# A change to a kernel

A Trainium2 kernel in Tile. Each change is traced through the code before it is run; then its result is given, and at the end why.

## The inputs

From the reference program:

~~~python
D_MODEL = 2048
BATCH = 1
SEQ = 256
DEPTH = 2
MLSTM_HEADS = 4
MLSTM_V_DIM = D_MODEL // (2 * MLSTM_HEADS)
MLSTM_QK_DIM = MLSTM_V_DIM // 2
MLSTM_CHUNK = 64
CONV_WIDTH = 4
HEAD_DIM = 64
ATTN_HEADS = D_MODEL // (2 * HEAD_DIM)
KV_HEADS = 4
WINDOW = 128
ATTN_BLOCK = WINDOW
D_FF = 4 * D_MODEL
NORM_EPS = 1e-6
N_MOD = 6
MLSTM_QK_W = MLSTM_HEADS * MLSTM_QK_DIM
MLSTM_V_W = MLSTM_HEADS * MLSTM_V_DIM
ATTN_Q_W = ATTN_HEADS * HEAD_DIM
ATTN_KV_W = KV_HEADS * HEAD_DIM
D_MIX = MLSTM_V_W + ATTN_Q_W
IN_SIZES = (MLSTM_QK_W, MLSTM_QK_W, MLSTM_V_W, MLSTM_V_W, MLSTM_HEADS, MLSTM_HEADS, ATTN_Q_W, ATTN_KV_W, ATTN_KV_W)
D_IN = sum(IN_SIZES)
N_A_LAYERS = DEPTH // 2
N_B_LAYERS = DEPTH - N_A_LAYERS
S5_WIDTH = D_MODEL
S5_GROUP = 16
S5_GROUPS = S5_WIDTH // S5_GROUP
S5_STATE = 64
DT_MIN = 1e-3
DT_MAX = 1e-1
FOX_HEAD_DIM = 128
FOX_HEADS = D_MODEL // FOX_HEAD_DIM
FOX_WIDTH = FOX_HEADS * FOX_HEAD_DIM
Q_BLOCK = 128
RMS_EPS = 1e-6
NEG_INF = -1e30
def setup_inputs(seed=0):
    out = dict(first_inputs(seed))
    for name, value in second_inputs(seed + 1).items():
        if name != "x":
            out[name + "_2"] = value
    return out
def setup_inputs(seed=0):
    import zlib
    import numpy as np
    out = dict(_drawn_inputs(seed))
    spreads = {}
    factors = {'conv_b': 8.0,
     'b_i': 8.0,
     'g_mlstm_head': 3.274,
     'norm_post_2': 3.005,
     's5_a_re_2': 8.0,
     's5_b_glu_2': 8.0,
     'kv_norm_2': 4.75}
    for name, (base, spread) in spreads.items():
        noise = np.random.default_rng([zlib.crc32(name.encode()), seed]).standard_normal(out[name].shape)
        drawn = base * np.exp(spread * noise) if base else spread * noise
        out[name] = jnp.asarray(drawn.astype(out[name].dtype))
    for name, factor in factors.items():
        out[name] = (out[name] * factor).astype(out[name].dtype)
    return out
~~~

## The kernel

This version passes the check below. Parts that the changes do not touch are left out, as marked.

~~~python
from collections import deque
from contextlib import ExitStack
import concourse.bass as bass
import concourse.tile as tile
from concourse import mybir
from concourse._compat import with_exitstack
F32 = mybir.dt.float32
F32R = mybir.dt.float32r
AF = mybir.ActivationFunctionType
ALU = mybir.AluOpType
AX = mybir.AxisListType
D = 2048
# ... lines 13 to 25 left out
    if len(shape) == 4:
        return v.rearrange("p (a b c) -> p a b c", b=shape[2], c=shape[3])
    if len(shape) == 5:
        return v.rearrange("p (a b c d) -> p a b c d", b=shape[2], c=shape[3], d=shape[4])
    return v
def flat(a):
    return a.rearrange("p a b -> p (a b)")
class Net:
    def __init__(self, ctx, tc, A, plan):
        self.ctx, self.tc, self.nc, self.A = ctx, tc, tc.nc, A
        self.plan = [it + (j,) for it in plan for j in range(2)]
        pool = lambda name, bufs, **k: ctx.enter_context(tc.tile_pool(name=name, bufs=bufs, **k))
        PS = dict(space=bass.MemoryType.PSUM)
        self.p_const = pool("const", 1)
        self.p_raw = pool("raw", RAW_BUFS)
        self.p_w = pool("w", W_BUFS)
        self.p_slot = pool("slot", N_SLOT)
        self.p_mid = pool("mid", N_MID)
        self.p_tab = pool("tab", 3)
        self.p_st = pool("st", 2)
        self.p_cols = pool("cols", 4)
        self.p_dram = pool("dram", 1, space=bass.MemoryType.DRAM)
        self.ps_g = pool("ps_g", 4, **PS)
        self.ps_m = pool("ps_m", 4, **PS)
        self.yctx = None
        self.y_pool()
        self.ident = self.const("ident", [128, 128])
        self.onesw = self.const_set("onesw", [128, 256], 1.0)
        self.mhalf = self.const_set("mhalf", [128, 16], -0.5)
        self.dma_at = 0
        self.proc_at = 0
        self.raws = deque()
        self.halves = deque()
        self.made = 0
        self.used = 0
        self.slack = 1
        self.later = []
        self.ada_pend = deque()
# ... lines 64 to 69 stand in the diff
            self.yctx.close()
        self.yctx = self.ctx.enter_context(ExitStack())
        self.p_y = self.yctx.enter_context(
            self.tc.tile_pool(name="h" if h else "y", bufs=1 if h else 4, reuse_waits="tile"))
    def const(self, name, shape):
        t = self.p_const.tile(shape, F32, name=name, tag=name)
        self.nc.sync.dma_start(out=t, in_=self.A[name])
        return t
    def const_set(self, name, shape, v):
        t = self.p_const.tile(shape, F32, name=name, tag=name)
        self.nc.gpsimd.memset(t, v)
        return t
    def slot(self, shape, dt=F32, name="s", pool=None):
        n = 1
        for s in shape[1:]:
            n *= s
        assert n <= SLOT, shape
        pool = pool or self.p_slot
        t = pool.tile([128, SLOT], dt, name=name, tag="slot")
        return shaped(t[:, :n], shape)
    def wide(self, name, pool=None):
        ts = [self.slot([128, 1024], name=name, pool=pool) for _ in range(2)]
        return lambda n: ts[n // 2][:, (n % 2) * 512:(n % 2) * 512 + 512]
    def mid(self, w=512, name="mid", shape=None):
        t = self.p_mid.tile([128, 512], F32, name=name, tag="mid")
        return shaped(t[:, :w], shape) if shape else t[:, :w]
    def bank(self, name="pm"):
        return self.ps_m.tile([128, 512], F32, name=name, tag="pm")
    def gbank(self):
        return self.ps_g.tile([128, 512], F32, name="pg", tag="pg")
    def stat(self, w, name):
        return self.p_st.tile([128, w], F32, name=name, tag=name)
    def load_x(self, src=None):
        src = src or self.dx
        self.x = [self.wide("x") for _ in range(2)]
        for t in range(2):
            for h in range(2):
                pair = self.x[t]
# ... lines 108 to 117 left out
            if it[0] == "w" and self.made + 1 > self.used + W_BUFS - self.slack:
                break
            self.load_to(self.proc_at + RAW_BUFS)
            raw = self.raws.popleft()
            if it[0] == "w":
                self.split(raw)
            else:
                self.ada_block(it, raw)
            self.proc_at += 1
        self.load_to(self.proc_at + RAW_BUFS)
    def load_to(self, n):
        while self.dma_at < min(n, len(self.plan)):
            it = self.plan[self.dma_at]
            r = self.p_raw.tile([128, 1024], F32, name="raw", tag="raw")
            j = it[4]
            self.nc.sync.dma_start(out=r, in_=self.A[it[1]][it[2], it[3]][:, j * 1024:(j + 1) * 1024])
            self.raws.append(r)
            self.dma_at += 1
    def split(self, raw):
        nc = self.nc
        wh = self.p_w.tile([128, 1024], F32R, name="wh", tag="wh")
        wl = self.p_w.tile([128, 1024], F32R, name="wl", tag="wl")
        nc.scalar.activation(out=wh, in_=raw, func=AF.Copy)
        nc.vector.tensor_sub(wl, raw, wh.bitcast(F32))
        self.halves.append((wh, wl))
        self.made += 1
    def take(self):
        if not self.halves:
            self.pump()
        return self.halves.popleft()
    def done(self):
        self.tick()
        now, self.later = self.later, []
        for d, fn in now:
            if d <= 0:
                fn()
            else:
                self.later.append((d - 1, fn))
# ... lines 156 to 162 stand in the diff
                    break
                except StopIteration:
                    q.popleft()
    def defer(self, d, fn):
        self.later.append((d, fn))
    def drain(self, q=None):
        q = self.bg if q is None else q
        while q:
            for _ in q.popleft():
                pass
    def ada_setup(self):
        nc = self.nc
        c = self.const("c_col", [128, KT])
        self.bada = self.const("bada_col", [128, 2, 6, KT])
        self.gpre = self.const("gpre_col", [128, 2, 2, KT])
        th = self.stat(KT, "cth")
        nc.scalar.activation(out=th, in_=c, func=AF.Tanh, scale=0.5)
        self.cact = self.p_const.tile([128, KT], F32, name="cact", tag="cact")
        nc.vector.scalar_tensor_tensor(out=self.cact, in0=th, scalar=1.0, in1=c, op0=ALU.add, op1=ALU.mult)
        nc.vector.tensor_scalar(out=self.cact, in0=self.cact, scalar1=0.5, scalar2=None, op0=ALU.mult)
    def ada_block(self, it, raw):
        nc = self.nc
        _, name, n, kb, h = it
        if kb == 0 and h == 0:
            while len(self.ada_pend) >= 2:
                self.ada_run()
            self.ada_acc = self.mid(name="acc")
        acc = self.ada_acc
        for j in range(2):
            s = raw[:, j * 512:(j + 1) * 512]
            i = kb * 4 + h * 2 + j
            c = self.cact[:, i:i + 1]
            if i == 0:
                nc.vector.tensor_scalar(out=acc, in0=s, scalar1=c, scalar2=None, op0=ALU.mult)
            else:
                nc.vector.scalar_tensor_tensor(out=acc, in0=s, scalar=c, in1=acc, op0=ALU.mult, op1=ALU.add)
        if kb == 3 and h == 1:
            self.ada_pend.append((int(name[-1]), n // 4, n % 4, acc))
# ... lines 201 to 209 left out
        ps = self.bank()
# ... lines 211 to 251 left out
    def new_xt(self, n=KT):
        return ([self.slot([128, 4, 256], F32R, name="xh") for _ in range(n // 4)],
                [self.slot([128, 4, 256], F32R, name="xl") for _ in range(n // 4)])
    def modulate(self, src, hi, lo, gain=None, shift=None):
# ... lines 256 to 260 left out
        if shift is None:
            for m in range(4):
                g = gain[:, m:m + 1]
                nc.scalar.activation(out=hi[:, m], in_=src[:, m], func=AF.Copy, scale=g)
# ... lines 265 to 269 left out
        for a in range(0, 4, n):
            f = self.mid(n * w, "hf", [128, n, w])
            for m in range(n):
                g, h = gain[:, a + m:a + m + 1], shift[:, a + m:a + m + 1]
                if m % 2:
                    nc.scalar.activation(out=f[:, m], in_=src[:, a + m], func=AF.Identity, scale=g, bias=h)
# ... lines 276 to 281 left out
        ps = self.bank("tp")
# ... lines 283 to 307 left out
        nc.tensor.matmul(ps, lhsT=x[0][:, s], rhs=wh, start=start, stop=False)
        nc.tensor.matmul(ps, lhsT=x[0][:, s], rhs=wl, start=False, stop=False)
        nc.tensor.matmul(ps, lhsT=x[1][:, s], rhs=wh, start=False, stop=stop)
    def mm_feat(self, ps, x, wh, wl, start, stop):
        nc = self.nc
        nc.tensor.matmul(ps, lhsT=wh, rhs=x[0], start=start, stop=False)
        nc.tensor.matmul(ps, lhsT=wh, rhs=x[1], start=False, stop=False)
        nc.tensor.matmul(ps, lhsT=wl, rhs=x[0], start=False, stop=stop)
    def g_tok(self, xt, kts, head=None, tail=None):
        ps = [self.gbank() for _ in range(2)]
# ... lines 318 to 326 left out
        if head:
            ws = [self.take() for _ in range(a)]
# ... lines 329 to 339 left out
        if tail:
            ws = [self.take() for _ in range(nh - b)]
# ... lines 342 to 348 left out
    def g_feat(self, xt, kts):
        ps = [self.gbank() for _ in range(2)]
# ... lines 351 to 378 left out
        ps = self.gbank()
# ... lines 380 to 404 left out
    def scaled(self, t, r, st):
        sc = []
        for n in range(4):
            v = self.mid(name="sc")
            self.nc.scalar.activation(out=v, in_=self.x[t](n), func=AF.Copy, scale=r)
            sc.append(v)
        st["sc", t] = sc
    def finish(self, st, last, spec, y_of):
# ... lines 413 to 417 left out
        ps = last(tail)
# ... lines 419 to 424 left out
        self.rows_to_xt(lambda b: st["sc", 0][b], xt, 0, 4, spec)
        y_of(1, ps[1])
        self.tile_tail(1, st, spec)
        return xt, lambda: self.rows_to_xt(lambda b: st["sc", 1][b], xt, 1, 4, spec)
    def out_proj(self, xt, kts, gg, spec):
        nc = self.nc
        st = dict(ys=[self.wide("y", self.p_y) for _ in range(2)], ssq=[self.stat(4, f"ossq{t}") for t in range(2)])
# ... lines 432 to 453 left out
    def mlp(self, l, xt, hook, spec):
        nc = self.nc
        st = dict(ys=[self.wide("ya", self.p_y) for _ in range(2)], ssq=[self.stat(4, f"ossq{t}") for t in range(2)])
# ... lines 457 to 496 left out
    def start(self):
        self.load_x(self.A["x"])
        self.dx = self.A["x"]
        self.ada_setup()
        self.mixer_consts()
        self.fox_consts()
        self.s5_consts()
        keep = [self.slot([128, 4, 256], name="xn") for _ in range(4)]
        st = {}
        for t in range(2):
            ss = self.stat(4, f"x2{t}")
            for n in range(4):
                self.square(self.x[t](n), ss[:, n:n + 1])
            s = self.stat(1, "x2s")
            self.nc.vector.tensor_reduce(out=s, in_=ss, axis=AX.X, op=ALU.add)
            self.scaled(t, self.rs(s, D), st)
            self.rows_to_xt(lambda b: st["sc", t][b], None, t, 4, dict(keep=keep))
        xt = self.new_xt()
        key = ("col", 0, 0)
        def built(b):
            c = self.ada_state[key]
            s = slice(b * 4, b * 4 + 4)
            self.modulate(keep[b], xt[0][b], xt[1][b], c[:, 1, s], c[:, 0, s])
        self.on_scale = built
        self.pump()
        self.ada_flush()
        self.on_scale = None
        return xt
    def mixer_consts(self):
        self.mask = self.const("cmask", [128, 128])
        self.sinks = self.p_const.tile([128, 2, 16], F32, name="sinks", tag="sinks")
        self.nc.sync.dma_start(out=self.sinks, in_=self.A["sinks"].to_broadcast([128, 2, 16]))
        self.gbias = self.const("gbias", [64, 2])
        self.convw = self.const("convw", [128, 2, 8, 5])
        self.gattn = self.const("gattn", [128, 2, 8])
    def attn_gen(self, l, qT, kT, va, ha):
        nc = self.nc
        mx = self.p_st.tile([128, 2, 16], F32, name="mx", tag="mx")
        den = self.p_st.tile([128, 2, 16], F32, name="den", tag="den")
        heads = [(8 * m + 4 * e + a, m, a, 64 * e) for m in range(2) for e in range(2) for a in range(4)]
        st, tabs = {}, {}
# ... lines 538 to 544 stand in the diff
            tab = tabs.pop(i)
            ps = self.bank("sc")
            q = qT[m][p0:p0 + 64, j]
            nc.tensor.matmul(ps[:, 0:128], lhsT=q[:, 0:128], rhs=kT[p0:p0 + 64, m, 0:128], start=True, stop=True)
            nc.tensor.matmul(ps[:, 128:384], lhsT=q[:, 128:256], rhs=kT[p0:p0 + 64, m, 0:256], start=True, stop=True)
            s = self.mid(384, "s")
            nc.vector.tensor_tensor_reduce(out=s[:, 0:128], in0=ps[:, 0:128], in1=tab[:, 128:256], scale=1.0,
                                           scalar=NEG, op0=ALU.add, op1=ALU.max, accum_out=mx[:, 0, h:h + 1])
            nc.vector.tensor_tensor_reduce(out=s[:, 128:384], in0=ps[:, 128:384], in1=tab, scale=1.0,
                                           scalar=NEG, op0=ALU.add, op1=ALU.max, accum_out=mx[:, 1, h:h + 1])
            nm = self.stat(2, "nm")
            nc.vector.tensor_scalar(out=nm, in0=mx[:, :, h], scalar1=self.sinks[:, l, h:h + 1],
                                    scalar2=-1.0, op0=ALU.max, op1=ALU.mult)
            nc.scalar.activation(out=s[:, 0:128], in_=s[:, 0:128], func=AF.Exp, bias=nm[:, 0:1],
                                 accum_out=den[:, 0, h:h + 1])
            nc.scalar.activation(out=s[:, 128:384], in_=s[:, 128:384], func=AF.Exp, bias=nm[:, 1:2],
                                 accum_out=den[:, 1, h:h + 1])
            es = self.stat(2, "es")
            nc.scalar.activation(out=es, in_=nm, func=AF.Exp, bias=self.sinks[:, l, h:h + 1])
            nc.vector.tensor_tensor(out=den[:, :, h], in0=den[:, :, h], in1=es, op=ALU.add)
            st[i] = s
        def flip(i):
            s = st.pop(i)
            ps = self.bank("pt")
            for b in range(3):
                nc.tensor.transpose(ps[:, b * 128:(b + 1) * 128], s[:, b * 128:(b + 1) * 128], self.ident)
            pt = self.mid(384, "pt")
            nc.scalar.activation(out=pt, in_=ps[:, 0:384], func=AF.Copy)
            st["p", i] = pt
        def pv(i):
            h = heads[i][0]
            pt = st.pop(("p", i))
            if i % 4 == 0:
                st["o"] = self.bank("o")
            o = st["o"]
            e = i % 4
            c = slice(h // 4 * 64, h // 4 * 64 + 64)
            nc.tensor.matmul(o[:, e * 64:e * 64 + 64], lhsT=pt[:, 0:128], rhs=va[:, 0, c], start=True, stop=True)
# ... lines 583 to 605 left out
    def ha_gen(self, l, ha, axt):
        nc = self.nc
        scs = []
        for t in range(2):
# ... lines 610 to 616 left out
            sc = []
            for i in range(2):
                v = self.mid(name="sc")
                nc.scalar.activation(out=v, in_=ha[t][:, i * 512:(i + 1) * 512], func=AF.Copy, scale=r)
                sc.append(v)
            scs.append(sc)
            if t == 1:
                self.rows_to_xt(lambda b: scs[0][b], axt, 0, 2, dict(gain=self.gattn[:, l]))
            yield
        yield
        self.rows_to_xt(lambda b: scs[1][b], axt, 1, 2, dict(gain=self.gattn[:, l]))
        yield
    def gate_gen(self, l, pg, out):
        nc = self.nc
        gt = [self.slot([128, 4, 256], name="gate") for _ in range(2)]
        R = lambda i, p=0: gt[i // 4][p:p + 32, i % 4]
        f = R(0, 32)
        nc.scalar.activation(out=f, in_=pg[32:64, 0:256], func=AF.Identity, bias=self.gbias[32:64, l:l + 1])
        nc.scalar.activation(out=R(1), in_=pg[0:32, 0:256], func=AF.Identity, bias=self.gbias[0:32, l:l + 1])
        yield
        a = R(2, 32)
        nc.vector.scalar_tensor_tensor(out=a, in0=f, scalar=-1.0, in1=f, op0=ALU.mult, op1=ALU.max)
        nc.scalar.activation(out=a, in_=a, func=AF.Exp, scale=-1.0)
        nc.scalar.activation(out=a, in_=a, func=AF.Ln, bias=1.0)
        yield
        one = self.onesw[0:32, :]
        nc.vector.scalar_tensor_tensor(out=a, in0=f, scalar=0.0, in1=a, op0=ALU.min, op1=ALU.subtract)
        nc.vector.tensor_copy(R(3), a)
        nc.vector.tensor_tensor_scan(out=R(4), data0=one, data1=R(3), initial=0.0, op0=ALU.mult, op1=ALU.add)
        nc.vector.tensor_tensor(out=R(1), in0=R(1), in1=R(4), op=ALU.subtract)
        nc.vector.tensor_tensor_scan(out=R(5), data0=one, data1=R(1), initial=0.0, op0=ALU.mult, op1=ALU.max)
        nc.vector.tensor_tensor(out=R(6), in0=R(4), in1=R(5), op=ALU.add)
        negu = self.p_st.tile([32, 256], F32, name="negu", tag="negu", bufs=1)
        nc.vector.tensor_scalar(out=negu, in0=R(5), scalar1=-1.0, scalar2=None, op0=ALU.mult)
        nc.scalar.activation(out=R(7), in_=R(6), func=AF.Exp, scale=-1.0)
        yield
        yield
        ps = self.bank("gt")
        for t in range(2):
            for i, r in enumerate((1, 7)):
                nc.tensor.transpose(ps[:, (t * 2 + i) * 32:(t * 2 + i) * 32 + 32], R(r)[:, t * 128:(t + 1) * 128],
                                    self.ident[0:32, 0:32])
        cols = self.p_st.tile([128, 2, 2, 32], F32, name="gcol", tag="gcol")
        nc.vector.tensor_copy(cols.rearrange("p a b c -> p (a b c)"), ps[:, 0:128])
# ... lines 661 to 667 stand in the diff
            for e in range(2):
# ... lines 669 to 678 stand in the diff
                                           op0=ALU.add, op1=ALU.mult)
    def mlstm_gen(self, qk, vm, gs, num, sc):
        nc = self.nc
        cols, negu = gs["cols"], gs["negu"]
        st = {}
        def stage_a(h):
            psA, psB = self.bank("sA"), self.bank("sB")
            q, k = qk[0][:, h], qk[1][:, h]
            nc.tensor.matmul(psA[:, 0:256], lhsT=k[:, 0:128], rhs=q, start=True, stop=True)
            nc.tensor.matmul(psA[:, 256:384], lhsT=k[:, 128:256], rhs=q[:, 128:256], start=True, stop=True)
            for o, r in ((0, 0), (128, 128), (256, 128)):
                nc.tensor.matmul(psB[:, o:o + 128], lhsT=self.ident[0:32, h:h + 1].to_broadcast([32, 128]),
                                 rhs=negu[:, r:r + 128], start=True, stop=(o == 128))
                if o != 128:
                    nc.tensor.matmul(psB[:, o:o + 128], lhsT=self.ident, rhs=self.mask, start=False, stop=True)
            e = self.mid(384, "e")
            nc.scalar.activation(out=e[:, 0:256], in_=psB[:, 0:256], func=AF.Exp, bias=cols[:, 0, 0, h:h + 1])
            nc.scalar.activation(out=e[:, 256:384], in_=psB[:, 256:384], func=AF.Exp, bias=cols[:, 1, 0, h:h + 1])
            pt = self.mid(384, "mp")
            nc.vector.scalar_tensor_tensor(out=pt, in0=psA[:, 0:384], scalar=0.25 * 128.0 ** -0.5, in1=e,
                                           op0=ALU.mult, op1=ALU.mult)
            st[h] = pt
        def stage_b(h):
            pt = st.pop(h)
            for t in range(2):
                pn = self.bank("pn")
                if t == 0:
                    nc.tensor.matmul(pn[:, 0:257], lhsT=pt[:, 0:128], rhs=vm[0][:, h], start=True, stop=True)
                else:
                    nc.tensor.matmul(pn[:, 0:257], lhsT=pt[:, 128:256], rhs=vm[0][:, h], start=True, stop=False)
                    nc.tensor.matmul(pn[:, 0:257], lhsT=pt[:, 256:384], rhs=vm[1][:, h], start=False, stop=True)
                nc.scalar.activation(out=num[t][:, h], in_=pn[:, 0:257], func=AF.Copy)
                self.square(pn[:, 0:256], sc[:, 0, t, h:h + 1])
        for i in range(6):
            if i >= 2:
                stage_b(i - 2)
            if i < 4:
                stage_a(i)
            if i in (1, 2, 3, 5):
                yield
        a, b = sc[:, 1], sc[:, 2]
        for t in range(2):
            d = num[t][:, :, 256]
# ... lines 722 to 724 left out
        nc.vector.tensor_tensor(out=a, in0=sc[:, 0], in1=b, op=ALU.mult)
# ... lines 726 to 730 left out
    def hm_gen(self, l, c, ps, gh, num, sc, hxt):
        nc = self.nc
        th = []
        for t in range(2):
            v = self.mid(name="th")
            nc.scalar.activation(out=v, in_=ps[t], func=AF.Tanh, scale=0.5)
            nc.vector.scalar_tensor_tensor(out=v, in0=v, scalar=1.0, in1=gh, op0=ALU.add, op1=ALU.mult)
            th.append(v)
        yield
        for t in range(2):
            for h in range(2):
                o = th[t][:, h * 256:h * 256 + 256]
                nc.vector.scalar_tensor_tensor(out=o, in0=num[t][:, 2 * c + h, 0:256],
                                               scalar=sc[:, 2, t, 2 * c + h:2 * c + h + 1], in1=o,
                                               op0=ALU.mult, op1=ALU.mult)
        yield
        for t in range(2):
            self.put(hxt, c, t, self.flip4(self.quads(th[t])), {})
        yield
    def mixer(self, l, xt, hook, spec):
        nc = self.nc
        vm = [self.slot([128, 4, 257], name="vm") for _ in range(2)]
        def v_out(c, ps):
            for t in range(2):
                nc.scalar.activation(out=vm[t][:, 2 * c:2 * c + 2, 0:256],
                                     in_=ps[t].rearrange("p (h d) -> p h d", d=256), func=AF.Copy)
        for t in range(2):
            nc.gpsimd.memset(vm[t][:, :, 256:257], 1.0)
        v_out(0, self.g_tok(xt, range(KT), head=hook))
        pf, pt = self.g_mixed(xt)
        kva = self.slot([128, 4, 256], name="kva")
        kT, va = kva[:, 0:2], kva[:, 2:4]
        nc.scalar.activation(out=flat(kT), in_=pf, func=AF.Copy)
        nc.vector.tensor_copy(flat(va), pt)
        ha = [self.slot([128, 1024], name="ha", pool=self.p_y) for _ in range(2)]
        qT = {}
        for m in range(2):
            ps = self.g_feat(xt, range(KT))
            qT[m] = self.slot([128, 4, 256], name="qT")
            for b in range(2):
                nc.scalar.activation(out=flat(qT[m][:, b * 2:b * 2 + 2]), in_=ps[b], func=AF.Copy, scale=0.125)
            if m == 0:
# ... lines 773 to 797 stand in the diff
    def sincos(self, th, sn, cs, w):
        nc = self.nc
        TT, TS, ST = nc.vector.tensor_tensor, nc.vector.tensor_scalar, nc.vector.scalar_tensor_tensor
        t = [self.mid(w, "sct") for _ in range(3)]
        k, y2, p = t
        big = 12582912.0
        TS(out=k, in0=th, scalar1=0.15915494309189535, scalar2=big, op0=ALU.mult, op1=ALU.add)
        TS(out=k, in0=k, scalar1=big, scalar2=None, op0=ALU.subtract)
        for c in (6.28125, 0.0019353071693331003, 1.0253131677018246e-11):
            ST(out=th, in0=k, scalar=-c, in1=th, op0=ALU.mult, op1=ALU.add)
        TS(out=th, in0=th, scalar1=0.5, scalar2=None, op0=ALU.mult)
        TT(out=y2, in0=th, in1=th, op=ALU.mult)
        yield
        f = 1.0
        co = [1.0]
        for n in range(1, 16):
            f *= n
            co.append(1.0 / f)
        TS(out=p, in0=y2, scalar1=-co[15], scalar2=None, op0=ALU.mult)
        for n in (13, 11, 9, 7, 5, 3):
            sg = 1.0 if (n // 2) % 2 == 0 else -1.0
            ST(out=p, in0=p, scalar=sg * co[n], in1=y2, op0=ALU.add, op1=ALU.mult)
        ST(out=p, in0=p, scalar=1.0, in1=th, op0=ALU.add, op1=ALU.mult)
        yield
        TS(out=k, in0=y2, scalar1=-co[14], scalar2=None, op0=ALU.mult)
        for n in (12, 10, 8, 6, 4, 2):
            sg = 1.0 if (n // 2) % 2 == 0 else -1.0
            ST(out=k, in0=k, scalar=sg * co[n], in1=y2, op0=ALU.add, op1=ALU.mult)
        TS(out=k, in0=k, scalar1=1.0, scalar2=None, op0=ALU.add)
        ST(out=sn, in0=p, scalar=2.0, in1=k, op0=ALU.mult, op1=ALU.mult)
        ST(out=cs, in0=p, scalar=-2.0, in1=p, op0=ALU.mult, op1=ALU.mult)
        TS(out=cs, in0=cs, scalar1=1.0, scalar2=None, op0=ALU.add)
        yield
    def s5_consts(self):
        self.gs5 = self.const("gs5", [128, KT])
        self.dcol = self.const("dcol", [128, 32])
        self.i16 = self.const("i16", [128, 16])
        self.bglu = self.const("bglu", [128, KT])
# ... lines 836 to 842 left out
    def s5_tables(self):
# ... lines 844 to 860 left out
        A = self.p_st.tile([128, 2, 128], F32, name="abar", tag="abar", bufs=1)
# ... lines 862 to 911 left out
        def kstage(qq, ct, bb, cn):
            pk = [self.bank("kk") for _ in range(2)]
# ... lines 914 to 938 left out
        pend = deque()
        zr = None
        for qq in range(18):
            if qq < 16:
                fetch(qq + 1)
                cb = cbs.pop(qq)
# ... lines 945 to 961 left out
            if qq < 16:
# ... lines 963 to 969 left out
                nc.vector.tensor_copy(cn[:, 0], cb[:, 0, 0])
                TS(out=cn[:, 1], in0=cb[:, 0, 1], scalar1=-1.0, scalar2=None, op0=ALU.mult)
                cc = [co[:, r, 64 + qq * 4:64 + qq * 4 + 4].unsqueeze(2).to_broadcast([128, 4, 16]) for r in range(2)]
                g4 = lambda a: a.rearrange("p (g c) -> p g c", c=16)
                t64 = g4(tm[:, 0:64])
                TT(out=g4(bb[:, 0, 0:64]), in0=g4(cb[:, 1, 0]), in1=cc[0], op=ALU.mult)
                TT(out=t64, in0=g4(cb[:, 1, 1]), in1=cc[1], op=ALU.mult)
                TT(out=bb[:, 0, 0:64], in0=bb[:, 0, 0:64], in1=tm[:, 0:64], op=ALU.subtract)
                TT(out=g4(bb[:, 1, 0:64]), in0=g4(cb[:, 1, 0]), in1=cc[1], op=ALU.mult)
                TT(out=t64, in0=g4(cb[:, 1, 1]), in1=cc[0], op=ALU.mult)
                TT(out=bb[:, 1, 0:64], in0=bb[:, 1, 0:64], in1=tm[:, 0:64], op=ALU.add)
                pend.append((qq, ct, bb, cn))
            yield
        ebs = {}
        def fetch2(b):
            if b < 16:
                et = self.slot([128, 8, 2, 64], name="et")
                bt = self.slot([128, 8, 2, 64], name="bt")
                for j in range(8):
                    nc.gpsimd.dma_start(out=et[j * 16:j * 16 + 16].rearrange("p g r s -> p (g r s)"),
                                        in_=self.d_e[j:j + 1, b * 1024:b * 1024 + 1024].to_broadcast([16, 1024]))
                nc.gpsimd.dma_start(out=bt.rearrange("p g r s -> p (g r s)"), in_=self.A["s5b1"][b])
                ebs[b] = (et, bt)
        fetch2(0)
        yield
        for b in range(16):
            et, bt = ebs.pop(b)
            t = [self.mid(512, "tb", [128, 8, 64]) for _ in range(2)]
            E_ = [et[:, :, r] for r in range(2)]
            B_ = [bt[:, :, r] for r in range(2)]
            o = self.slot([128, 8, 2, 64], name="ob")
            TT(out=o[:, :, 0], in0=B_[0], in1=E_[0], op=ALU.mult)
            TT(out=t[0], in0=B_[1], in1=E_[1], op=ALU.mult)
            TT(out=o[:, :, 0], in0=o[:, :, 0], in1=t[0], op=ALU.subtract)
            yield
            TT(out=o[:, :, 1], in0=B_[0], in1=E_[1], op=ALU.mult)
            TT(out=t[1], in0=B_[1], in1=E_[0], op=ALU.mult)
# ... lines 1007 to 1013 stand in the diff
        ug = self.slot([128, 8, 128], name="ug")
        for t in range(2):
            for qa in range(4):
                nc.gpsimd.dma_start(out=ug[qa * 32 + t * 16:qa * 32 + t * 16 + 16],
                                    in_=us[t][:, qa * 128:qa * 128 + 128])
        tabs = {}
        def fetch(kind, i):
            b = self.slot([128, 8, 128], name="tz" if kind else "bp")
            if kind == 0:
                nc.sync.dma_start(out=b.rearrange("p a b -> p (a b)"), in_=self.d_b[c * 4 + i])
            else:
                g0 = (c * 8 + i * 2) * 4
                for j in range(8):
                    src = self.d_z[g0 * 16:g0 * 16 + 128].rearrange("(g c) m -> c g m", c=16)[:, :, 16 * j:16 * j + 128]
                    nc.sync.dma_start(out=b[j * 16:j * 16 + 16], in_=src)
            tabs[kind, i] = b
        yield
        fetch(0, 0)
        uo = self.slot([128, 8, 8, 16], name="uo")
        nc.scalar.activation(out=uo, in_=ug.rearrange("p j (q c) -> p q j c", c=16), func=AF.Copy)
        yield
        fetch(0, 1)
        U = self.slot([128, 8, 128], name="U")
        for h in range(2):
            ps = self.flip4([uo[:, h * 4 + i].rearrange("p j c -> p (j c)") for i in range(4)])
            nc.scalar.activation(out=U[:, h * 4:h * 4 + 4], in_=ps, func=AF.Copy)
        fetch(0, 2)
        yield
        sx = self.slot([128, 4, 2, 2, 64], name="sx")
        def product(ps, kind, h):
            for i in range(4):
                w = tabs[kind, h * 2 + i // 2]
                for qa in range(4):
                    nc.tensor.matmul(ps[qa * 32:qa * 32 + 32, i * 128:i * 128 + 128],
                                     lhsT=U[:, h * 4 + i, qa * 32:qa * 32 + 32], rhs=w[:, (i % 2) * 4 + qa],
                                     start=True, stop=True)
        for h in range(2):
# ... lines 1051 to 1090 left out
    def s5_out(self, H, Y, yT):
        nc = self.nc
        TT, TS, ST = nc.vector.tensor_tensor, nc.vector.tensor_scalar, nc.vector.scalar_tensor_tensor
        tabs = {}
        def fetch(i):
            if i < 16:
                b = self.slot([128, 2, 4, 128], name="cp")
                nc.sync.dma_start(out=b.rearrange("p r g m -> p (r g m)"), in_=self.d_c[i])
                tabs[i] = b
# ... lines 1100 to 1102 left out
        def flips(c):
            yT[c] = self.slot([128, 4, 256], name="yT")
            g = yg.pop(c)
            for jb in range(2):
                ps = self.flip4([g[:, 7 - (jb * 4 + i)] for i in range(4)])
                nc.scalar.activation(
                    out=yT[c].rearrange("p f (n j) -> p j f n", j=8)[:, jb * 4:jb * 4 + 4],
                    in_=ps.rearrange("p j (f n) -> p j f n", f=4), func=AF.Copy, scale=0.5)
        for c in range(4):
            yg[c] = self.slot([128, 8, 128], name="yg")
            for h in range(2):
                ct = [tabs.pop(c * 4 + h * 2 + i) for i in range(2)]
                ph = [self.bank("yh") for _ in range(2)]
# ... lines 1116 to 1136 left out
                nc.scalar.activation(out=s, in_=s, func=AF.Tanh, scale=0.7978845608028654)
# ... lines 1138 to 1145 left out
    def s5(self, xt, hook, spec):
# ... lines 1147 to 1151 left out
        for c in range(4):
            ps = self.g_tok(xt, range(KT), head=hook if c == 0 else None)
            us = []
            for t in range(2):
                u = self.mid(512, "u")
                nc.scalar.activation(out=u, in_=ps[t], func=AF.Copy)
                us.append(u)
            self.bg.append(self.s5_in(c, us, H, Y))
        for c in range(4):
            if c == 0:
                self.bg.append(self.s5_scan(H))
                self.bg.append(self.s5_out(H, Y, yT))
            ps = self.g_feat(xt, range(KT))
            z = self.slot([128, 4, 256], name="zs")
            for b in range(2):
                th = self.mid(name="th")
                nc.scalar.activation(out=th, in_=ps[b], func=AF.Tanh, scale=0.5)
                nc.vector.scalar_tensor_tensor(out=flat(z[:, b * 2:b * 2 + 2]), in0=th, scalar=1.0, in1=ps[b],
                                               op0=ALU.add, op1=ALU.mult)
            zs.append(z)
        self.drain()
# ... lines 1173 to 1179 left out
        for n in range(4):
            ps = self.g_feat(yt, range(KT))
            for b in range(2):
                th = self.mid(name="th")
                for m in range(2):
                    k = n * 4 + b * 2 + m
                    nc.scalar.activation(out=th[:, m * 256:m * 256 + 256], in_=ps[b][:, m * 256:m * 256 + 256],
                                         func=AF.Tanh, scale=0.5, bias=self.bglu[:, k:k + 1])
# ... lines 1188 to 1191 left out
                nc.scalar.activation(out=hi, in_=f, func=AF.Copy, scale=0.25)
# ... lines 1193 to 1205 left out
    def fox_gate(self, pg, out):
        nc = self.nc
        w = [self.mid(256, "fg") for _ in range(3)]
        f, a, c = (v[0:32] for v in w)
        nc.scalar.activation(out=f, in_=pg[0:32, 0:256], func=AF.Identity, bias=self.kvbf[:, 0:1])
        nc.vector.scalar_tensor_tensor(out=a, in0=f, scalar=-1.0, in1=f, op0=ALU.mult, op1=ALU.max)
        yield
        nc.scalar.activation(out=a, in_=a, func=AF.Exp, scale=-1.0)
        nc.scalar.activation(out=a, in_=a, func=AF.Ln, bias=1.0)
# ... lines 1215 to 1222 left out
        ps = self.bank("fc")
# ... lines 1224 to 1229 left out
    def fox_attn(self, qT, kT, v, o, gs):
# ... lines 1231 to 1233 left out
        def rows(p):
            if p < 8:
                nb[p] = self.mid(512, "nb")
                for e in range(2):
                    nc.sync.dma_start(out=nb[p][:, e * 256:e * 256 + 256],
                                      in_=gs["ncum"][2 * p + e:2 * p + e + 1].to_broadcast([128, 256]))
        def scores(h):
# ... lines 1241 to 1249 left out
            if h % 2:
                nb.pop(h // 2)
# ... lines 1252 to 1254 left out
            nc.vector.tensor_tensor_reduce(out=b[:, 0:128], in0=ps[:, 0:128], in1=b[:, 0:128], scale=1.0, scalar=NEG,
                                           op0=ALU.add, op1=ALU.max, accum_out=mx[:, 0:1])
            nc.vector.tensor_tensor_reduce(out=b[:, 128:384], in0=ps[:, 128:384], in1=b[:, 128:384], scale=1.0,
                                           scalar=NEG, op0=ALU.add, op1=ALU.max, accum_out=mx[:, 1:2])
            cc = gs["ccol"][:, :, h]
# ... lines 1260 to 1262 left out
            nc.scalar.activation(out=b[:, 0:128], in_=b[:, 0:128], func=AF.Exp, bias=mx[:, 0:1], accum_out=den[:, 0:1])
            nc.scalar.activation(out=b[:, 128:384], in_=b[:, 128:384], func=AF.Exp, bias=mx[:, 1:2],
# ... lines 1265 to 1268 left out
        def flip(h):
            b = st.pop(h)
# ... lines 1271 to 1276 left out
        def pv(h):
            g, e = h // 4, h % 4
            pt = st.pop(("p", h))
# ... lines 1280 to 1304 left out
    def fox(self, xt, hook, keep):
        nc = self.nc
        kT, v, qT = [], [], {}
        for c in range(4):
# ... lines 1309 to 1312 left out
            v.append(w)
        pg = self.g_gate(xt)
        gs = {}
        self.bg.append(self.fox_gate(pg, gs))
        xq = self.new_xt()
        for c in range(4):
# ... lines 1319 to 1327 left out
            kT.append(k)
        o = [self.wide("fo") for _ in range(2)]
        for c in range(4):
            ps = self.g_feat(xq, range(KT))
            q = self.slot([128, 4, 256], name="fq")
            for b in range(2):
                nc.scalar.activation(out=flat(q[:, b * 2:b * 2 + 2]), in_=ps[b], func=AF.Copy, scale=128.0 ** -0.5)
            qT[c] = q
            if c == 0:
                self.bg.append(self.fox_attn(qT, kT, v, o, gs))
        oxt = self.new_xt()
        def z_gen(c, ps):
            w = []
            for t in range(2):
                th = self.mid(name="th")
                nc.scalar.activation(out=th, in_=ps[t], func=AF.Tanh, scale=0.5)
                nc.vector.scalar_tensor_tensor(out=th, in0=th, scalar=1.0, in1=ps[t], op0=ALU.add, op1=ALU.mult)
                w.append(th)
# ... lines 1346 to 1352 left out
        for c in range(4):
            ps = self.g_tok(xq, range(KT))
            self.bg.append(z_gen(c, ps))
        self.drain()
        gg = self.row_gain("npost", 1)
        self.out_proj(oxt, range(KT), gg, None)
def chunk(name, n, kbs):
    return [("w", name, n, kb) for kb in kbs]
def spread(ws, ads):
    out, ads, acc = [], list(ads), 0.0
    r = len(ads) / len(ws)
    for w in ws:
        acc += r
        while acc >= 1 and ads:
            out.append(ads.pop(0))
            acc -= 1
        out.append(w)
    return out + ads
def ada_items(l, vecs):
    return [("a", f"w_ada{l}", v * 4 + j, kb) for v in vecs for j in range(4) for kb in range(4)]
def mixer_items(l):
    it = []
    for n in range(9):
        if n == 4:
            it += [("w", f"w_gate{l}", 0, 0)]
        it += chunk(f"w_in{l}", n, range(4))
    for n in range(4):
        it += chunk(f"w_out{l}", n, (2, 3, 0, 1))
    return it
def mlp_items(l):
    it = []
    for g in range(8):
        for c in range(2):
            it += chunk(f"w_up{l}", 2 * g + c, range(4))
        for n in range(4):
            it += chunk(f"w_down{l}", n, (2 * g, 2 * g + 1))
    return it
def plan():
    p = [("a", "w_ada0", v * 4 + j, kb) for j in range(4) for v in range(2) for kb in range(4)]
    m = mixer_items(0)
    p += spread(m[:-4], ada_items(0, (2, 3, 4))) + m[-4:]
    m = mlp_items(0)
    p += spread(m[:-12], ada_items(1, (0, 1)) + ada_items(0, (5,)) + ada_items(1, (3, 4))) + m[-12:]
# ... lines 1396 to 1402 stand in the diff
        p += chunk("w_glu", n, range(4))
    for n in range(4):
        p += chunk("w_s5out", n, range(4))
    for n in range(4, 8):
        p += chunk("w_kv", n, range(4))
    p += [("w", "w_kvgate", 0, 0)]
    for n in range(4):
        p += chunk("w_kv", n, range(4))
    for n in range(8):
        p += chunk("w_fin", n, range(4))
    for n in range(4):
        p += chunk("w_fout", n, range(4))
    return p
@with_exitstack
def tile_net(ctx, tc, A, out):
    ctx.enter_context(tc.manual_schedule())
    net = Net(ctx, tc, A, plan())
    net.out = out
    xt = net.start()
    hook = None
    for l in range(2):
        xt, hook = net.mixer(l, xt, hook, lambda: net.cols(l, 1))
        if l == 1:
            net.side.append(net.s5_tables())
        xt, hook = net.mlp(l, xt, hook, (lambda: net.cols(1, 0)) if l == 0 else (lambda: dict(gain=net.gs5)))
        net.drain(net.side)
    keep = []
    def fox_spec():
        keep.extend(net.slot([128, 4, 256], name="xn") for _ in range(4))
        return dict(gain=net.gfox[:, 0], keep=keep)
    xt, hook = net.s5(xt, hook, fox_spec)
    net.fox(xt, hook, keep)
def _blocks(np, w):
    k, n = w.shape
    return np.ascontiguousarray(
        w.reshape(k // 512, 4, 128, n // 512, 512).transpose(3, 0, 2, 1, 4)).reshape(n // 512, k // 512, 128, 2048)
def _cols(np, v):
    a = v.reshape(v.shape[:-1] + (v.shape[-1] // 128, 128))
    return np.ascontiguousarray(np.moveaxis(a, -1, 0))
def layout(np, i):
    f = lambda n: np.asarray(i[n])
    A = {}
# ... lines 1445 to 1458 left out
    A["alibi"] = np.where(ok[None], -sl[:, None, None] * dist[None], NEG).astype(np.float32)
# ... lines 1460 to 1514 left out
    A = {n[3:]: nc.dram_tensor(n, a.shape, mybir.dt.from_np(a.dtype), kind="ExternalInput").ap()
         for n, a in arrays.items()}
# ... lines 1517 to 1521 left out
~~~

## The check

Each version is built for the chip and then run in the instruction-level simulator with its race detector on. The run must end, and the outputs must be finite and agree with the reference within bounds. A version can fail by a data race, a semaphore race, a deadlock, NaN or inf, wrong values, a read of memory that it has not written, or a refusal by the build. The simulator fills memory that was never written with NaN and refuses most reads of bytes that still belong to an earlier tile. Tile gives a tile its slot at its first write; tiles of one tag take their slots in the order in which the code first writes them, while other ready work may be reordered; a deadlock over slots is found when the kernel is built. The race detector takes semaphore waits and drains, with what follows from them, as order. Queue order serves between TensorE's matmuls and transposes, except in the row-tile case below; on another engine it does not order a compute instruction's write after an earlier compute instruction's read, whatever the distance. It also counts as data races, when nothing orders them, two engines on one PSUM bank and 32-partition quadrant, reads included; two matmuls from different row tiles of one tiling mode into one bank and quadrant; and two Pool instructions in which different Q7 cores both read or both write the same 16 partitions, the cores being counted from each operand's start partition. A wait on an engine's compute instruction covers its earlier compute instructions. Most reads of SBUF or PSUM bytes last written under another tensor's name are refused, padding included.

## Change 1, to the kernel above

~~~diff
--- before.py
+++ after.py
@@ -64,6 +64,7 @@
         self.ada_state = {}
         self.bg = deque()
         self.side = deque()
+        self.lanes = [self.bg, self.side]
         self.on_scale = None
     def y_pool(self, h=False):
         if self.yctx is not None:
@@ -156,7 +157,7 @@
         self.used += 1
         self.pump()
     def tick(self):
-        for q in (self.bg, self.side):
+        for q in self.lanes:
             while q:
                 try:
                     next(q[0])
@@ -538,7 +539,7 @@
         def table(i):
             if i < 16:
                 tabs[i] = self.p_tab.tile([128, 256], F32, name="tab", tag="tab")
-                nc.sync.dma_start(out=tabs[i], in_=self.A["alibi"][heads[i][0]])
+                nc.gpsimd.dma_start(out=tabs[i], in_=self.A["alibi"][heads[i][0]])
         def scores(i):
             h, m, j, p0 = heads[i]
             table(i + 2)
@@ -661,7 +662,7 @@
         out["cols"] = cols
         out["negu"] = negu
         yield
-    def conv(self, l, ps, ft0, qk):
+    def conv_gen(self, l, ps, ft0, qk):
         nc = self.nc
         for b in range(2):
             acc = self.mid(name="cv")
@@ -669,10 +670,11 @@
                 w = self.convw[:, l, ft0 + b * 2 + e]
                 x = ps[b][:, e * 256:e * 256 + 256]
                 a = acc[:, e * 256:e * 256 + 256]
-                nc.vector.tensor_scalar(out=a, in0=x, scalar1=w[:, 3:4], scalar2=w[:, 4:5], op0=ALU.mult, op1=ALU.add)
+                nc.scalar.activation(out=a, in_=x, func=AF.Identity, scale=w[:, 3:4], bias=w[:, 4:5])
                 for sh in (1, 2, 3):
                     nc.vector.scalar_tensor_tensor(out=a[:, sh:], in0=x[:, 0:256 - sh], scalar=w[:, 3 - sh:4 - sh],
                                                    in1=a[:, sh:], op0=ALU.mult, op1=ALU.add)
+                yield
             th = self.mid(name="th")
             nc.scalar.activation(out=th, in_=acc, func=AF.Tanh, scale=0.5)
             nc.vector.scalar_tensor_tensor(out=flat(qk[:, b * 2:b * 2 + 2]), in0=th, scalar=1.0, in1=acc,
@@ -773,25 +775,29 @@
                 self.bg.append(self.attn_gen(l, qT, kT, va, ha))
         pg = self.g_gate(xt)
         gs = {}
-        self.bg.appendleft(self.gate_gen(l, pg, gs))
+        lane = deque()
+        self.lanes.append(lane)
+        lane.append(self.gate_gen(l, pg, gs))
         axt = self.new_xt(8)
         self.bg.append(self.ha_gen(l, ha, axt))
         qk = [self.slot([128, 4, 256], name="qk") for _ in range(2)]
         for c in range(2):
             ps = self.g_feat(xt, range(KT))
-            self.conv(l, ps, c * 4, qk[c])
+            lane.append(self.conv_gen(l, ps, c * 4, qk[c]))
         v_out(1, self.g_tok(xt, range(KT)))
         num = [self.slot([128, 4, 257], name="num", pool=self.p_y) for _ in range(2)]
         sc = self.p_st.tile([128, 3, 2, 4], F32, name="msc", tag="msc")
-        self.bg.append(self.mlstm_gen(qk, vm, gs, num, sc))
+        lane.append(self.mlstm_gen(qk, vm, gs, num, sc))
         hxt = self.new_xt(8)
         for c in range(2):
             gh = self.mid(name="gh")
             nc.gpsimd.dma_start(out=gh, in_=self.A["ghead"][l, c:c + 1].to_broadcast([128, 512]))
             nc.vector.tensor_scalar(out=gh, in0=gh, scalar1=0.5, scalar2=None, op0=ALU.mult)
             ps = self.g_tok(xt, range(KT))
-            self.bg.append(self.hm_gen(l, c, ps, gh, num, sc, hxt))
+            lane.append(self.hm_gen(l, c, ps, gh, num, sc, hxt))
         self.drain()
+        self.drain(lane)
+        self.lanes.pop()
         self.ada_flush()
         oxt = (hxt[0] + axt[0], hxt[1] + axt[1])
         return self.out_proj(oxt, list(range(8, 16)) + list(range(8)), self.ada_state[("gg", l, 2)], spec)
@@ -1007,7 +1013,7 @@
             TT(out=o[:, :, 1], in0=o[:, :, 1], in1=t[1], op=ALU.add)
             nc.gpsimd.dma_start(out=self.d_b[b], in_=o.rearrange("p g r s -> p (g r s)"))
             fetch2(b + 1)
-            for _ in range(5):
+            for _ in range(4):
                 yield
     def s5_in(self, c, us, H, Y):
         nc = self.nc
@@ -1396,7 +1402,7 @@
     m = mixer_items(1)
     p += spread(m[:-4], ada_items(1, (2,))) + m[-4:]
     m = mlp_items(1)
-    p += spread(m[:64], ada_items(1, (5,))) + m[64:]
+    p += m[:88] + spread(m[88:116], ada_items(1, (5,))) + m[116:]
     for n in range(8):
         p += chunk("w_s5in", n, range(4))
     for n in range(4):
~~~

### Trace

1. The diff, hunk by hunk.
- `__init__`: `self.lanes = [self.bg, self.side]`.
- `tick`: iterates `self.lanes`.
- `table(i)`: the alibi load into tag `tab` (3 bufs) moves from `nc.sync` to `nc.gpsimd`.
- `conv` becomes `conv_gen`: the first tap moves to ScalarE, with a yield after each of four feature tiles. It touches gbanks `ps`, mids `cv` and `th`, and slot `qk`.
- `mixer`: a third lane holds gate, conv 0, conv 1, mlstm, hm 0, hm 1; it is drained and popped before `ada_flush`.
- `s5_tables`: five trailing yields per block become four.
- `plan`: layer 1's sixteen `ada_items(1, (5,))` move from the first 64 MLP items to items 88..115.

2. Do the lane objects stay valid? `self.lanes` holds the same deques as `self.bg` and `self.side`, and every printed use mutates them (`append`, `popleft`). The new lane is appended last, and `self.lanes.pop()` removes that one. `drain(lane)` passes through `self.bg if q is None else q`, so an empty deque is not mistaken for None. The lane is empty when popped, so no generator is lost.

3. The lane's trips. Each plan entry gives two halves through `for j in range(2)`. A full product has four entries, hence eight halves; taking one `done()` per half gives eight ticks (the product bodies are left out). `gate_gen` has five yields. It is appended before the c=0 `g_feat`: ticks 1..5 reach its yields and tick 6 ends it. `conv_gen` yields 2 x 2 = 4 times. Conv 0, appended after that product, uses ticks 1..4 of the c=1 product and ends on tick 5. Conv 1 does the same inside the v product. `mlstm_gen` starts in the first hm product.

4. Can a deferred conv hold PSUM banks that a later product needs, so that program order deadlocks? Tag `pg` has four slots. Call pg's bank number 0: c=0 takes 1, 2; c=1 takes 3, 4; v takes 5, 6; hm 0 takes 7, 8; hm 1 takes 9, 10. Bank 4 needs bank 0's slot, and `gate_gen` reads `pg` before its first yield, on tick 1 of c=0. Banks 5, 6 need conv 0's slots; its last `x=ps[b]` read comes on tick 4 of c=1, before the v product. Banks 7, 8 follow conv 1's last read on tick 4 of v. Banks 9, 10 follow the immediate `v_out(1, ...)`. `hm_gen` 0 may be late, but nothing before the drains takes a fifth bank after banks 7 and 8 beyond 9 and 10. The spacing holds.

5. Are producers before consumers within the lane? `mlstm_gen` reads `gs["cols"]` when first advanced. `tick` and `drain` advance only `q[0]`, and gate precedes it in the FIFO, so the key exists. Both convs also precede it, so `qk[0]` and `qk[1]` are written in code order before `stage_a`. `hm_gen` reads `sc` and `num` behind mlstm. `ha_gen` remains behind `attn_gen` in `bg`. Nothing printed in `bg` reads lane results.

6. The new ScalarE tap: `activation(out=a, in_=x, func=AF.Identity, scale=w[:, 3:4], bias=w[:, 4:5])`. Input is fp32 PSUM, output fp32 SBUF, scale and bias [128,1] pointers from partition 0. The Trainium skill's ScalarE page gives `func(scale*in+bias)` with per-partition pointers, as one single-rounding fma. The old mult-then-add differs only by rounding. All 256 columns of `a` are written before the shifted updates.

7. Could ScalarE read columns 256.. of `ps[b]` while VectorE still reads columns 0..255? That is the same bank and quadrant, and the Trainium skill's PSUM page counts read against read as a collision. Both APs belong to one `gbank` tile, and Tile's bank tracker serializes any same-bank pair of two engines within a tensor. The RAW edge through `acc` likewise crosses engines and gets a semaphore. No race is left.

8. Mid lifetimes: `acc` now spans two yields. `N_MID` is left out, so no total can be formed. During conv 0 the other lane is near the end of attention or in `ha_gen`, which holds up to four `sc` tiles; conv adds `acc` and briefly `th`; the ada path holds at most two pending plus the current one. `finish` in this kernel keeps up to eight `sc` tiles alongside deferred work, a heavier load than this. Nothing printed makes a cycle.

9. `ps_m` has four banks. Attention holds `o` across four heads; `sc` and `pt` are released inside their step. The lane adds `gt` in one step, `psA`, `psB` and `pn` in others, or the banks of `flip4` in `hm_gen`, each consumed before the yield. Only `o` survives a yield, and three remaining banks serve every transient, since each one's reader is traced before the next lane runs. `p_st` tags `negu` and `gcol` are single-use per layer; `nm` and `es` belong to attention alone.

10. `slot` and `p_y`: gate's two slots were already allocated with attention suspended and its `qT` live, so overlapping does not add to the peak. `qk` is first written later than before. `ha` takes two `p_y` slots and `num` two, equal to the four bufs. `out_proj` writes `ys` after both drains.

11. Alibi loads on the Pool queue: shape and dtype are unchanged, a plain DRAM-to-SBUF copy, legal for SWDGE. Refilling a `tab` slot waits on VectorE reads of an earlier head, traced earlier, so the in-order queue has no backward wait. Completion carries its own semaphore, so the `tab` reader is ordered.

12. `s5_tables`: dropping a yield changes only pacing. `et`/`bt` for b+1 are still fetched after b is consumed, and `net.drain(net.side)` precedes `s5`, whose `d_b` reads therefore follow every write.

13. The plan: `mlp_items(1)` has 8 x 16 = 128 entries; 88 + 28 + 12 = 128, so the weight order is preserved. Ada entries remain in kb order, 16/28 per weight, ending by entry 116. Is the gain of vector 5 ready? The lookup in `mlp` is left out. Layer 0 spreads its ada over `m[:-12]`, also to 116, so pending accumulators at that point already occur, though its own vector 5 lies near entries 46..70. In the layer 1 mixer, vector 2's entries run to 49 of 53 although `out_proj` starts after 37, so the last quarter is completed during the output product there. If the MLP lookup sits near `finish`, 116 suffices; an earlier lookup could be a missing key at build. The printed lines do not decide it.

14. Weighing: no printed line yields a fault. The riskiest new access is the deferred `ps` read in `conv_gen`, closed by its four yields fitting the next product's eight ticks ahead of the slot's reuse. The residual risks are the unseen gain lookup of step 13 and the unseen `N_MID`. The forecast is a pass.

Verdict before the run: it passes the check (chance of passing: 77 in 100).

### Result

The version passed the check.

## Why change 1 passed

A near version deadlocked:

~~~text
DeadlockException: Deadlock detected!
Tile wh_31615 (needed by I-31617, InstActivation from kernel.py::141) is waiting for a slot of tag 'wh' (without tag= or offset=, a tile's tag is its name) of pool 'w' (bufs=7); all of that tag's slots are held by wh_31487, wh_31505, wh_31523, wh_31541, wh_31559, wh_31577, wh_31597.
Tile pg_31584 (needed by I-31591, InstMatmult from kernel.py::309) is waiting for a slot of tag 'pg' (without tag= or offset=, a tile's tag is its name) of pool 'ps_g' (bufs=4); all of that tag's slots are held by pg_29364, pg_31437, pg_31438, pg_31583.
[cut]
~~~

From that version to this one:

~~~diff
--- before.py
+++ after.py
@@ -798,5 +798,5 @@
         self.drain()
         self.drain(lane)
-        self.lanes.remove(lane)
+        self.lanes.pop()
         self.ada_flush()
         oxt = (hxt[0] + axt[0], hxt[1] + axt[1])
~~~

The riskiest place is removing the third lane. `self.drain()` empties `self.bg` and `self.drain(lane)` empties `lane`. `self.lanes.pop()` removes by position, and `lane` was appended last.

The near version used `self.lanes.remove(lane)`. Python's `list.remove` takes the first equal element, and two empty deques are equal. In layer 0 that is `self.bg`, so `tick` never advances it again. In layer 1 the first equal element is `self.side`, empty at that point. Generators appended later to `self.bg` run only in a drain.

The message shows all four `pg` slots held, with `pg_31584` waiting. It does not name the holders' readers. Likely `pg_29364` is the gate bank of `fox_gate`, `pg_31437` and `pg_31438` are the banks of the first `z_gen`, and `pg_31583` is half of the next product. That product needs its second bank before `self.drain()` can trace the reads that free the others. The `wh` wait follows, since the weight slots wait on the stalled matmuls.

The rule comes from Python and the code; the message shows the slot cycle. The near version builds no program.

The trace in hindsight. Step 2 decided it: it states that `pop()` removes the last-appended lane, though it does not consider equality of empty deques. Steps 3 and 4 support it with the ticks and bank slots, on left-out product bodies.

Step 8 is false in "at most two pending plus the current one": `while len(self.ada_pend) >= 2` runs before `self.ada_acc` is opened, so it is one pending plus the current one. Its "up to eight `sc` tiles" in `finish` is unsupported: the printed lines read `st["sc", 0]` before `self.tile_tail(1, st, spec)`, and the calls of `scaled` there are left out.

Steps 8 and 9 rest on the left-out `N_MID` and attention lines, and step 13 on the left-out gain lookup. The pass settles these doubts for the build and the simulator: the mid slots suffice and the vector 5 key exists in time. The chip was not run.

To carry over. When a change adds and removes work queues in a list, check whether the removal goes by position, identity or equality: drained deques are equal, so `remove` can take another queue, and PSUM banks read only by its later generators are then never released before the drain.
